# Mixer tail: the PE order of the second gate, slot transposes and head transposes, and the ACT/DVE shares of evacuating and splitting the SSM output

A Trainium2 kernel in raw Bass, reviewed for correctness before it was run.

## The reference

~~~python
import math
import jax, jax.numpy as jnp
from jax import lax
import numpy as np
D_MODEL = 1024
BATCH = 1
SEQ = 1024
DEPTH = 1
SSM_GROUP = 16
SSM_GROUPS = 32
SSM_WIDTH = SSM_GROUP * SSM_GROUPS
SSM_STATE = 64
HEAD_DIM = 64
HEADS_PER_GROUP = 8
ATTN_PATTERNS = ((128, 1), (512, 4), (2048, 16))
N_ATTN_GROUPS = 3
ATTN_WIDTH = HEADS_PER_GROUP * HEAD_DIM
QKV_WIDTH = N_ATTN_GROUPS * ATTN_WIDTH
QBLK = 128
IN_WIDTH = SSM_WIDTH + 3 * QKV_WIDTH + 2 * D_MODEL
SPLIT_POINTS = (SSM_WIDTH, SSM_WIDTH + QKV_WIDTH, SSM_WIDTH + 2 * QKV_WIDTH,
                SSM_WIDTH + 3 * QKV_WIDTH, SSM_WIDTH + 3 * QKV_WIDTH + D_MODEL)
N_EXPERTS = 64
TOP_K = 8
N_EXPERT_GROUPS = 8
TOPK_GROUPS = 4
EXPERT_HIDDEN = 256
SHARED_HIDDEN = 256
ROUTED_SCALE = 2.5
DISPATCH_BLK = 128
LN_EPS = 1e-5
DEEPNORM_ALPHA = (2 * DEPTH) ** 0.25
DEEPNORM_BETA = (8 * DEPTH) ** -0.25
kernel_name = "s5_dilated_attn_gated_moe_deepnorm"
def layer_norm(x, g, b):
    xf = x.astype(jnp.float32)
    mu = jnp.mean(xf, axis=-1, keepdims=True)
    var = jnp.mean(jnp.square(xf - mu), axis=-1, keepdims=True)
    y = (xf - mu) * lax.rsqrt(var + LN_EPS) * g.astype(jnp.float32) + b.astype(jnp.float32)
    return y.astype(x.dtype)
def swiglu(x, w_gate, w_up, w_down):
    return (jax.nn.silu(x @ w_gate) * (x @ w_up)) @ w_down
def s5_branch(u, lam_re, lam_im, log_dt, b_re, b_im, c_re, c_im, d_skip, w_glu):
    B, L, _ = u.shape
    f32 = jnp.float32
    lam = lax.complex(lam_re.astype(f32), lam_im.astype(f32))
    dt = jnp.exp(log_dt.astype(f32))[:, None]
    lam_bar = jnp.exp(lam * dt)
    b_bar = ((lam_bar - 1.0) / lam)[:, :, None] * lax.complex(b_re.astype(f32), b_im.astype(f32))
    c = lax.complex(c_re.astype(f32), c_im.astype(f32))
    ug = u.astype(f32).reshape(B, L, SSM_GROUPS, SSM_GROUP)
    bu = jnp.einsum('blgc,gpc->blgp', ug.astype(jnp.complex64), b_bar)
    a = jnp.broadcast_to(lam_bar, (1, L) + lam_bar.shape)
    def combine(e1, e2):
        a1, s1 = e1
        a2, s2 = e2
        return a1 * a2, a2 * s1 + s2
    _, states = lax.associative_scan(combine, (a, bu), axis=1)
    y = jnp.real(jnp.einsum('blgp,gcp->blgc', states, c)) + d_skip.astype(f32) * ug
    y = jax.nn.gelu(y.reshape(B, L, SSM_WIDTH))
    y = y * jax.nn.sigmoid(y @ w_glu.astype(f32))
    return y.astype(u.dtype)
def dilated_window_attention(q, k, v, window, dilation):
    B, L, H, Dh = q.shape
    steps = window // dilation
    n = L // dilation
    nb = -(-n // QBLK)
    pad = nb * QBLK - n
    def to_blocks(t):
        t = t.reshape(B, n, dilation, H, Dh).transpose(0, 2, 3, 1, 4)
        t = jnp.pad(t, ((0, 0), (0, 0), (0, 0), (0, pad), (0, 0)))
        return t.reshape(B, dilation, H, nb, QBLK, Dh)
    def with_prev(t):
        prev = jnp.pad(t, ((0, 0), (0, 0), (0, 0), (1, 0), (0, 0), (0, 0)))[:, :, :, :-1]
        return jnp.concatenate([prev, t], axis=4)
    qb = to_blocks(q)
    kc = with_prev(to_blocks(k))
    vc = with_prev(to_blocks(v))
    s = jnp.einsum('bdhnqc,bdhnkc->bdhnqk', qb, kc).astype(jnp.float32) * (HEAD_DIM ** -0.5)
    qi = jnp.arange(QBLK)[:, None]
    kj = jnp.arange(2 * QBLK)[None, :]
    dist = qi + QBLK - kj
    blk = jnp.arange(nb)[:, None, None]
    allowed = (dist >= 0) & (dist <= steps) & (blk * QBLK + kj - QBLK >= 0)
    s = jnp.where(allowed, s, -jnp.inf)
    m = jnp.max(s, axis=-1, keepdims=True)
    p = jnp.exp(s - m)
    denom = jnp.sum(p, axis=-1)
    o = jnp.einsum('bdhnqk,bdhnkc->bdhnqc', p, vc.astype(jnp.float32)) / denom[..., None]
    lse = m[..., 0] + jnp.log(denom)
    def from_blocks(t):
        t = t.reshape((B, dilation, H, nb * QBLK) + t.shape[5:])[:, :, :, :n]
        t = jnp.moveaxis(t, 3, 1)
        return t.reshape((B, L, H) + t.shape[4:])
    return from_blocks(o), from_blocks(lse)
def token_mixer(x, w_in, b_in, lam_re, lam_im, log_dt, b_re, b_im, c_re, c_im, d_skip,
                w_glu, w_br_ssm, w_br_attn, w_out):
    B, L, _ = x.shape
    proj = x @ w_in + b_in
    u, q, k, v, g_ssm, g_attn = jnp.split(proj, SPLIT_POINTS, axis=-1)
    y_ssm = s5_branch(u, lam_re, lam_im, log_dt, b_re, b_im, c_re, c_im, d_skip, w_glu) @ w_br_ssm
    q = q.reshape(B, L, N_ATTN_GROUPS, HEADS_PER_GROUP, HEAD_DIM)
    k = k.reshape(B, L, N_ATTN_GROUPS, HEADS_PER_GROUP, HEAD_DIM)
    v = v.reshape(B, L, N_ATTN_GROUPS, HEADS_PER_GROUP, HEAD_DIM)
    outs, lses = [], []
    for g, (window, dilation) in enumerate(ATTN_PATTERNS):
        o_g, lse_g = dilated_window_attention(q[:, :, g], k[:, :, g], v[:, :, g], window, dilation)
        outs.append(o_g)
        lses.append(lse_g)
    wts = jax.nn.softmax(jnp.stack(lses, axis=0), axis=0)
    y_attn = jnp.einsum('gblh,gblhc->blhc', wts, jnp.stack(outs, axis=0))
    y_attn = y_attn.reshape(B, L, ATTN_WIDTH).astype(x.dtype) @ w_br_attn
    merged = jax.nn.sigmoid(g_ssm) * y_ssm + jax.nn.sigmoid(g_attn) * y_attn
    return merged @ w_out
def moe_ffn(x, router_w, router_bias, w_gate, w_up, w_down, sh_gate, sh_up, sh_down):
    B, L, D = x.shape
    N = B * L
    x2 = x.reshape(N, D)
    scores = jax.nn.sigmoid((x2 @ router_w).astype(jnp.float32))
    sel = scores + router_bias.astype(jnp.float32)
    grp_score = lax.top_k(sel.reshape(N, N_EXPERT_GROUPS, N_EXPERTS // N_EXPERT_GROUPS), 2)[0].sum(-1)
    _, top_grp = lax.top_k(grp_score, TOPK_GROUPS)
    grp_mask = jax.nn.one_hot(top_grp, N_EXPERT_GROUPS).sum(axis=1) > 0
    expert_mask = jnp.repeat(grp_mask, N_EXPERTS // N_EXPERT_GROUPS, axis=1)
    _, idx = lax.top_k(jnp.where(expert_mask, sel, -jnp.inf), TOP_K)
    gates = jnp.take_along_axis(scores, idx, axis=1)
    gates = gates / jnp.sum(gates, axis=-1, keepdims=True) * ROUTED_SCALE
    nk = N * TOP_K
    flat_e = idx.reshape(nk)
    order = jnp.argsort(flat_e)
    sorted_e = flat_e[order]
    tok = (order // TOP_K).astype(jnp.int32)
    gate_sorted = gates.reshape(nk)[order]
    counts = jnp.bincount(flat_e, length=N_EXPERTS)
    start = jnp.cumsum(counts) - counts
    pad_counts = (counts + DISPATCH_BLK - 1) // DISPATCH_BLK * DISPATCH_BLK
    pad_end = jnp.cumsum(pad_counts)
    pad_start = pad_end - pad_counts
    dest = pad_start[sorted_e] + jnp.arange(nk, dtype=jnp.int32) - start[sorted_e]
    n_rows = nk + N_EXPERTS * DISPATCH_BLK
    n_blocks = n_rows // DISPATCH_BLK
    row_tok = jnp.zeros((n_rows,), jnp.int32).at[dest].set(tok)
    row_gate = jnp.zeros((n_rows,), jnp.float32).at[dest].set(gate_sorted)
    blk_e = jnp.minimum(jnp.searchsorted(pad_end, jnp.arange(n_blocks, dtype=jnp.int32) * DISPATCH_BLK,
                                         side='right'), N_EXPERTS - 1)
    def expert_block(acc, blk):
        e, rows, g = blk
        yb = swiglu(x2[rows], w_gate[e], w_up[e], w_down[e])
        return acc.at[rows].add(yb * g[:, None].astype(x2.dtype)), None
    routed, _ = lax.scan(expert_block, jnp.zeros_like(x2),
                         (blk_e, row_tok.reshape(n_blocks, DISPATCH_BLK),
                          row_gate.reshape(n_blocks, DISPATCH_BLK)))
    shared = swiglu(x2, sh_gate, sh_up, sh_down)
    return (routed + shared).reshape(B, L, D)
def setup_inputs(seed: int = 0) -> dict:
    key = jax.random.key(seed)
    ks = jax.random.split(key, 32)
    f32 = jnp.float32
    nrm = lambda k, shape, scale: jax.random.normal(k, shape, f32) * scale
    Dl = DEPTH
    lam_re = -0.5 + nrm(ks[3], (Dl, SSM_GROUPS, SSM_STATE), 0.01)
    lam_im = math.pi * jnp.arange(SSM_STATE, dtype=f32) + nrm(ks[4], (Dl, SSM_GROUPS, SSM_STATE), 0.01)
    log_dt = jax.random.uniform(ks[5], (Dl, SSM_GROUPS), f32, math.log(1e-3), math.log(1e-1))
    return {
        "x": nrm(ks[0], (BATCH, SEQ, D_MODEL), 1.0),
        "w_in": nrm(ks[1], (Dl, D_MODEL, IN_WIDTH), D_MODEL ** -0.5),
        "b_in": nrm(ks[2], (Dl, IN_WIDTH), 0.02),
        "ssm_lam_re": lam_re,
        "ssm_lam_im": lam_im,
        "ssm_log_dt": log_dt,
        "ssm_b_re": nrm(ks[6], (Dl, SSM_GROUPS, SSM_STATE, SSM_GROUP), (2 * SSM_GROUP) ** -0.5),
        "ssm_b_im": nrm(ks[7], (Dl, SSM_GROUPS, SSM_STATE, SSM_GROUP), (2 * SSM_GROUP) ** -0.5),
        "ssm_c_re": nrm(ks[8], (Dl, SSM_GROUPS, SSM_GROUP, SSM_STATE), (2 * SSM_STATE) ** -0.5),
        "ssm_c_im": nrm(ks[9], (Dl, SSM_GROUPS, SSM_GROUP, SSM_STATE), (2 * SSM_STATE) ** -0.5),
        "ssm_d": nrm(ks[10], (Dl, SSM_GROUPS, SSM_GROUP), 1.0),
        "w_glu": nrm(ks[11], (Dl, SSM_WIDTH, SSM_WIDTH), SSM_WIDTH ** -0.5),
        "w_br_ssm": nrm(ks[12], (Dl, SSM_WIDTH, D_MODEL), SSM_WIDTH ** -0.5 * DEEPNORM_BETA),
        "w_br_attn": nrm(ks[13], (Dl, ATTN_WIDTH, D_MODEL), ATTN_WIDTH ** -0.5 * DEEPNORM_BETA),
        "w_out": nrm(ks[14], (Dl, D_MODEL, D_MODEL), D_MODEL ** -0.5 * DEEPNORM_BETA),
        "ln1_g": 1.0 + nrm(ks[15], (Dl, D_MODEL), 0.02),
        "ln1_b": nrm(ks[16], (Dl, D_MODEL), 0.02),
        "router_w": nrm(ks[17], (Dl, D_MODEL, N_EXPERTS), D_MODEL ** -0.5),
        "router_bias": nrm(ks[18], (Dl, N_EXPERTS), 0.01),
        "exp_w_gate": nrm(ks[19], (Dl, N_EXPERTS, D_MODEL, EXPERT_HIDDEN), D_MODEL ** -0.5),
        "exp_w_up": nrm(ks[20], (Dl, N_EXPERTS, D_MODEL, EXPERT_HIDDEN), D_MODEL ** -0.5),
        "exp_w_down": nrm(ks[21], (Dl, N_EXPERTS, EXPERT_HIDDEN, D_MODEL), EXPERT_HIDDEN ** -0.5 * DEEPNORM_BETA),
        "sh_w_gate": nrm(ks[22], (Dl, D_MODEL, SHARED_HIDDEN), D_MODEL ** -0.5),
        "sh_w_up": nrm(ks[23], (Dl, D_MODEL, SHARED_HIDDEN), D_MODEL ** -0.5),
        "sh_w_down": nrm(ks[24], (Dl, SHARED_HIDDEN, D_MODEL), SHARED_HIDDEN ** -0.5 * DEEPNORM_BETA),
        "ln2_g": 1.0 + nrm(ks[25], (Dl, D_MODEL), 0.02),
        "ln2_b": nrm(ks[26], (Dl, D_MODEL), 0.02),
    }
def reference(x, w_in, b_in, ssm_lam_re, ssm_lam_im, ssm_log_dt, ssm_b_re, ssm_b_im, ssm_c_re, ssm_c_im,
              ssm_d, w_glu, w_br_ssm, w_br_attn, w_out, ln1_g, ln1_b, router_w, router_bias,
              exp_w_gate, exp_w_up, exp_w_down, sh_w_gate, sh_w_up, sh_w_down, ln2_g, ln2_b):
    for l in range(DEPTH):
        mix = token_mixer(x, w_in[l], b_in[l], ssm_lam_re[l], ssm_lam_im[l], ssm_log_dt[l],
                          ssm_b_re[l], ssm_b_im[l], ssm_c_re[l], ssm_c_im[l], ssm_d[l],
                          w_glu[l], w_br_ssm[l], w_br_attn[l], w_out[l])
        x = layer_norm(DEEPNORM_ALPHA * x + mix, ln1_g[l], ln1_b[l])
        ffn = moe_ffn(x, router_w[l], router_bias[l], exp_w_gate[l], exp_w_up[l], exp_w_down[l],
                      sh_w_gate[l], sh_w_up[l], sh_w_down[l])
        x = layer_norm(DEEPNORM_ALPHA * x + ffn, ln2_g[l], ln2_b[l])
    return x
_drawn_inputs = setup_inputs
def setup_inputs(seed=0):
    import zlib
    import numpy as np
    out = dict(_drawn_inputs(seed))
    spreads = {}
    factors = {'b_in': 3.845,
     'ssm_lam_re': 64.0,
     'ssm_lam_im': 25.8,
     'ssm_log_dt': 29.304,
     'ssm_b_re': 33.632,
     'ssm_b_im': 36.944,
     'ssm_c_re': 36.496,
     'ssm_c_im': 34.4,
     'ln2_g': 7.869,
     'ln2_b': 7.862}
    for name, (base, spread) in spreads.items():
        noise = np.random.default_rng([zlib.crc32(name.encode()), seed]).standard_normal(out[name].shape)
        drawn = base * np.exp(spread * noise) if base else spread * noise
        out[name] = __import__('jax').numpy.asarray(drawn.astype(out[name].dtype))
    for name, factor in factors.items():
        out[name] = (out[name] * factor).astype(out[name].dtype)
    return out
~~~

## The kernel before

This version passed the check below.

Parts that the change does not touch are left out, as marked.

~~~python
from contextlib import ExitStack
import numpy as np
import concourse.bass as bass
from concourse import mybir
F32 = mybir.dt.float32
F32R = mybir.dt.float32r
BF16 = mybir.dt.bfloat16
FP16 = mybir.dt.float16
I32 = mybir.dt.int32
ALU = mybir.AluOpType
ACT = mybir.ActivationFunctionType
AX = mybir.AxisListType
P = 128
D = 1024
L = 1024
KD = D // P
NT = L // P
SSM_W, SSM_C, SSM_G, SSM_N = 512, 16, 32, 64
PAIRS = SSM_G // 2
T = 8
NCH = L // T
KP0 = (T - 1) * SSM_C
NG, NH, DH = 3, 8, 64
HP = NH // 2
QKV = NG * NH * DH
IN_W = SSM_W + 3 * QKV + 2 * D
C_Q, C_K, C_V, C_GS, C_GA = SSM_W, SSM_W + QKV, SSM_W + 2 * QKV, SSM_W + 3 * QKV, SSM_W + 3 * QKV + D
NB_COL = IN_W // P
ROW = DH + 2
NE, EH = 64, 256
TOPK = 8
CAP = 160
REST = CAP - P
WIDTHS = (CAP, 144, P, 112, 96)
EMPTY = 2048.0
ITEMS = 192
NEG = -1.0e30
ROUND = 1.5 * 2.0 ** 23
ALPHA = 2.0 ** 0.25
LN_EPS = 1e-5
LO = 2.0 ** -3
class Chain:
# ... lines 43 to 58 left out
    def end_loop(self, turns):
        assert self.n == self.per_turn, (self.n, self.per_turn)
        self.base, self.n = self.before + turns * self.per_turn, 0
def mm3(eng, out, lh, ll, rh, rl, first, last):
    eng.matmul(out, lh, rh, start=first, stop=False, skip_group_check=True)
    eng.matmul(out, lh, rl, start=False, stop=False, skip_group_check=True)
    return eng.matmul(out, ll, rh, start=False, stop=last, skip_group_check=True)
class Memory:
# ... lines 67 to 73 left out
    def sb(self, name, shape, dt=F32):
        return self.stack.enter_context(self.nc.sbuf_tensor(name, shape, dt))
    def ps(self, name, shape, dt=F32):
        return self.stack.enter_context(self.nc.psum_tensor(name, shape, dt))
    def sem(self, name):
        self.sems.append(self.nc.alloc_semaphore(name))
# ... lines 80 to 116 left out
SIN = [(-1.0) ** (6 - j) / float(np.prod(np.arange(1.0, 14 - 2 * j))) / 4.0 ** (6 - j) / 2.0 for j in range(7)]
COS = [(-1.0) ** (6 - j) / float(np.prod(np.arange(1.0, 13 - 2 * j))) / 4.0 ** (6 - j) * 2.0 for j in range(7)]
# ... lines 119 to 187 left out
class FirstWeights:
    RAW, WR, TURNS = 3, 2, NG * HP
# ... lines 190 to 219 left out
def mixer_input(nc, m, cst, io, xT_hi, xT_lo, keep, scr, first):
    with ExitStack() as stack:
        a = Memory(nc, stack)
        x_cols = keep["x_cols"]
        RAW, WR = 2, 2
# ... lines 225 to 270 left out
        TURNS = SSM_G // 4
# ... lines 272 to 283 left out
        N_PAR, N_LAM = 5, 3
# ... lines 285 to 393 left out
        def opening_tensor(pe, fill):
            for k in range(KD):
                hi_lo = ((xT_hi, w_hi, x_hi_made, w_hi_made), (xT_hi, w_lo, None, w_lo_made), (xT_lo, w_hi, x_lo_made, None))
                if k == 0:
                    for n, (x, w, x_made, w_made) in enumerate(hi_lo):
# ... lines 399 to 408 left out
                for s in range(NT):
                    ins = mm3(pe, u_bank(s), xT_hi[:, k, s:L:NT], xT_lo[:, k, s:L:NT],
                              w_hi[:, k % WR, :], w_lo[:, k % WR, :], False, k == KD - 1)
                    if k == KD - 1:
# ... lines 413 to 455 left out
        def opening_scalar(act):
# ... lines 457 to 459 left out
            def high(k):
                act.wait_ge(ld_x[k], 16)
                act.activation(xT_hi[:, k, :], x_cols[:, k, :], ACT.Copy).then_inc(x_hi_made, 1)
            def reversed_powers():
                act.wait_ge(pow_ready, 1)
# ... lines 465 to 499 left out
        def opening_vector(dve):
# ... lines 501 to 508 left out
            def low(k):
                dve.wait_ge(x_hi_made, k + 1)
                dve.tensor_tensor(xT_lo[:, k, :], x_cols[:, k, :], xT_hi[:, k, :].bitcast(F32), ALU.subtract).then_inc(x_lo_made, 1)
            denominators(dve, ch)
            for k in range(KD):
# ... lines 514 to 536 left out
            def stage(it):
                if it >= 2:
                    dve.wait_ge(turned, it - 1)
                J = (P, 2, T, SSM_C)
# ... lines 541 to 559 left out
class LateBuffers:
    def __init__(self, nc):
        with ExitStack() as stack:
            t = Memory(nc, stack)
            both = lambda name, k, n=P: [t.sb(f"{name}_{part}", [P, k, n], F32R) for part in ("hi", "lo")]
            self.sig = t.sb("m_sig", [P, 2, L])
            ba = both("m_ba", 4)
# ... lines 567 to 576 left out
            self.bias = t.sb("m_bias", [P, 2])
            self.hi, self.lo = ([t_[part] for t_ in (gs, ga, bs, ba)] for part in range(2))
            self.raw = [gs_raw[:, :, :], ga_raw[:, :, :], b_raw[:, 0, :, :], b_raw[:, 1, :, :]]
        self.y_att = [self.sig[:, w, :].rearrange("p (s c) -> p s c", s=NT) for w in range(2)]
# ... lines 581 to 591 left out
def attention(nc, m, cst, io, xT_hi, xT_lo, keep, scr, first, late, merged, opening):
    with ExitStack() as stack:
        a = Memory(nc, stack)
        opening_sync, opening_tensor, opening_scalar, opening_vector, opening_pool = opening
        RAW, WR = 3, 2
        NBLK, NU, TURNS = 8, 16, NG * HP
        GU = NU * HP
# ... lines 599 to 633 left out
        s5_done, s5_evac = a.sem("s5_done"), a.sem("s5_evac")
        y_raw, y_tok, y_T = keep["ut_all"], keep["u_tok"], merged[:, 0:4, :]
        HALVES = 2 * HP
        s5_op = first.v_raw[:, :, :].rearrange("p a b -> p (a b)").rearrange("p (j n) -> p j n", j=2)
        PAIR_AT = (7, 15, 19, 23, 27, 31, 33, 36, 38, 41, 44, 46, 49, 51, 53, 55)
        LATE = 16 * (HP - 1)
# ... lines 640 to 671 left out
        def width(w):
            h, blk, h2 = unit(w)
            return 256 if has_before(h // HP, blk) else P
        def sp_load_v(sp, n):
            g, k = n // (2 * KD), n % KD
# ... lines 677 to 702 left out
        def pe_v_step(pe, g, half, k, banks):
            n = 2 * KD * g + KD * half + k
            pe.wait_ge(vw_lo_made, n + 1)
            for bank in banks:
                blk = 4 * half + bank
                if k == 0 and half:
                    pe.wait_ge(v_evac, NBLK * g + bank + 1)
                if k == 0 and not half and g:
                    if bank < 2:
                        pe.wait_ge(m_ready, GU * g - 1 + bank)
                    else:
                        pe.wait_ge((tc_even, tc_odd)[bank - 2], GU * g // 2)
                lhs = [tokens(x[:, k, :], g, blk) for x in (xT_hi, xT_lo)]
                ins = mm3(pe, ps_st[:, bank, :], lhs[0], lhs[1], w_hi[:, n % WR, :], w_lo[:, n % WR, :], k == 0, k == KD - 1)
                if k == KD - 1:
                    ins.then_inc(v_done, 1)
# ... lines 719 to 741 left out
        def sp_turn(sp, h):
            for half in range(2):
# ... lines 744 to 747 left out
                sp.wait_ge(p_ready, NU * h + 8 * (half + 1))
                sp_store(sp, h // HP, h % HP, half)
        def raw_of(n):
            return k_first if n == 1 else qk_raw
# ... lines 752 to 760 left out
        def dve_split(dve, n):
            which = n % 2
            dve.wait_ge(qk_hi_made, n + 1)
            hi = qk_hi[which].bitcast(F32)
            if which:
                ins = dve.tensor_tensor(qk_lo[which], raw_of(n), hi, ALU.subtract)
            else:
                ins = dve.scalar_tensor_tensor(out=qk_lo[which], in0=raw_of(n), scalar=-LO, in1=hi, op0=ALU.mult, op1=ALU.subtract)
            ins.then_inc(qk_lo_made, 1)
        def pe_project(pe, step, h):
# ... lines 771 to 777 left out
            for k in (2 * part, 2 * part + 1):
                ins = mm3(pe, ps_p[:, half, :], qk_hi[which][:, k, :], qk_lo[which][:, k, :],
                          xT_hi[:, k, 512 * half:512 * half + 512], xT_lo[:, k, 512 * half:512 * half + 512],
                          k == 0, k == KD - 1)
            if part == 3:
# ... lines 783 to 786 left out
        def act_high(act, h, which, half):
            n, g, two = 4 * h + 2 * which + half, h // HP, (q_two, k_two)[which][h % 2]
            if n == 0:
                act.wait_ge(bias_ready, 1)
# ... lines 791 to 799 left out
        def dve_low(dve, h, which, half):
            n, g, par = 4 * h + 2 * which + half, h // HP, h % 2
            for h2 in range(2):
                rows, other = rows_of(h2), rows_of(1 - h2)
# ... lines 804 to 813 left out
        def pe_score(pe, w):
            h, blk, h2 = unit(w)
            g, par, before = h // HP, h % 2, has_before(h // HP, blk)
            if w % NU == 0:
                pe.wait_ge(proj_lo, 8 * (h + 1))
# ... lines 819 to 836 left out
        def pe_values(pe, w):
            h, blk, h2 = unit(w)
            g, hp = divmod(h, HP)
            pe.wait_ge((tc_even, tc_odd)[w % 2], w // 2 + 1)
            if w % GU == 0:
# ... lines 842 to 852 left out
        EARLY = 3
# ... lines 854 to 880 left out
        def dve_max(dve, w):
            h, blk, h2 = unit(w)
            g, n = h // HP, width(w)
            if w % NU % 8 == 0 and 0 < h <= 2 * HP:
                dve.wait_ge(stored[w % NU // 8], 16 * h)
            elif w % NU % 8 == 0 and h:
                dve.wait_ge(o_used, 2 * (h - 2 * HP - 1) + w % NU // 8 + 1)
            if w >= 2:
                dve.wait_ge(t_ready, w - 1)
# ... lines 890 to 904 left out
        def dve_units(dve, g, chw):
            for w in range(GU * g, GU * (g + 1) + 2):
# ... lines 907 to 932 left out
                if own and h + 1 == TURNS and u == 15:
                    split_lo(dve, 1, 1)
                if own and h % HP == HP - 1 and h + 1 < TURNS and u in (5, 8):
                    dve_split_v(dve, 2 * KD * (g + 1) + u // 8)
        def act_exp(act, w):
# ... lines 938 to 949 left out
        def act_units(act, g):
            for w in range(GU * g, GU * (g + 1) + 1):
# ... lines 952 to 972 left out
                if own and h + 1 == TURNS and u == 14:
                    split_hi(act, 1, 1)
                if own and h % HP == HP - 1 and h + 1 < TURNS and u in (4, 7):
                    act_split_v(act, 2 * KD * (g + 1) + u // 7)
        def half_of(n):
            hp, half = divmod(n, 2)
            return hp, half, NU * (2 * HP + hp) + 8 * (half + 1)
        def sp_load_prev(sp, n):
            hp, half, _ = half_of(n)
# ... lines 982 to 985 left out
            for g in range(NG - 1):
                for j in range(2):
                    sp.wait_ge(stored[j], 16 * (HP * g + hp + 1))
                sp.dma_start(late.prev[:, n % 2, :, g, :],
                             scr["att"][g].rearrange("(p s) c -> p s c", s=NT)[:, 4 * half:4 * half + 4, 2 * ROW * hp:2 * ROW * hp + 2 * ROW]
# ... lines 991 to 1072 left out
            wts = weights(n)[3]
            prev, own = late.prev[:, n % 2], by_head(o_stage[:, 4 * half:4 * half + 4, :])[:, :, :, 0:DH]
            pool.wait_ge(wts_ready, n + 1)
            pool.wait_ge(o_evac, units)
            flat = prev.rearrange("p b g (h c) -> p b (g h) c", c=ROW)[:, :, :, 0:DH]
            ch.do(pool.tensor_tensor(own, own, wts[:, :, 2].unsqueeze(3).broadcast_to((P, 4, 2, DH)), ALU.mult))
            ch.do(pool.tensor_tensor(flat, flat, wts[:, :, 0:2].rearrange("p b g h -> p b (g h)").unsqueeze(3).broadcast_to((P, 4, 4, DH)), ALU.mult))
            ch.do(pool.tensor_tensor(flat[:, :, 0:2], flat[:, :, 0:2], own, ALU.add))
            pool.sem_inc(o_used, 1)
            ch.do(pool.tensor_tensor(flat[:, :, 0:2], flat[:, :, 0:2], flat[:, :, 2:4], ALU.add))
            pool.sem_inc(y_ready, 1)
        LAST_ORDER = (0, 1, 2, 3)
        NAMES = ("gs", "ga", "bs", "ba")
        KS, BANK = (KD, KD, 4, 4), (6, 4, 2, 0)
        raw, hi, lo, sig, bias = late.raw, late.hi, late.lo, late.sig, late.bias
        (y_hi, y_lo), (ya_hi, ya_lo) = late.y2, late.ya
        rhs = ((xT_hi, xT_lo), (xT_hi, xT_lo), late.y2, late.ya)
        ld_m, hi_made, lo_made, done = ([a.sem(f"m_{n}_{what}") for n in NAMES] for what in ("ld", "hi", "lo", "done"))
        gate_bias_ready, sig_made, prod_made, out_made, added = a.sem("m_gate_bias_ready"), [a.sem("m_sig0"), a.sem("m_sig1")], a.sem("m_prod_made"), a.sem("m_out"), a.sem("m_added")
        ld_glu, glu_hi_made, glu_lo_made = a.sem("ld_glu"), a.sem("glu_hi_made"), a.sem("glu_lo_made")
        gelu_made, y_turned, y_hi_made, y_lo_made = a.sem("gelu_made"), a.sem("y_turned"), a.sem("y_hi_made"), a.sem("y_lo_made")
        z_done, z_sig, y2_made, y2_hi_made, y2_split = (a.sem(n) for n in ("glu_z", "glu_sig", "glu_y2", "glu_y2_hi", "glu_y2_lo"))
        ld_y, ya_turned, ya_hi_made, ya_lo_made = [a.sem("ld_y0"), a.sem("ld_y1")], a.sem("ya_turned"), a.sem("ya_hi_made"), a.sem("ya_lo_made")
        z_out = y_tok.rearrange("p s c -> p (s c)").rearrange("p (k t) -> p k t", k=4)
        tile = lambda t, s: t[:, :, P * s:P * s + P]
        by_slot = lambda row, h: row.rearrange("p (t s) -> p s t", s=NT)[:, 4 * h:4 * h + 4, :]
        bank = lambda b: ps_all[:, b, :]
        four = lambda b: ps_all[:, b, :].rearrange("p (c t) -> p c t", c=4)
        part = lambda t, n: t[:, n % 4, 512 * (n // 4):512 * (n // 4) + 512]
        half = lambda h: slice(512 * h, 512 * h + 512)
        tokens_of_head = lambda t, hp, f: t[:, hp, half(f)]
        w_in = io["w_in"][0].rearrange("(q k) n -> q k n", k=KD)
        src = (lambda j: w_in[:, :, bass.ds(C_GS + P * j, P)], lambda j: w_in[:, :, bass.ds(C_GA + P * j, P)],
               lambda j: io["w_br_ssm"][0].rearrange("(c p) n -> p c n", p=P)[:, :, bass.ds(P * j, P)],
               lambda j: io["w_br_attn"][0].rearrange("(c p) n -> p c n", p=P)[:, :, bass.ds(P * j, P)])
        def sp_last_group(sp):
            for n in range(2):
                sp_load_prev(sp, n)
            for p in range(2):
                sp_load_op(sp, p)
            for w in range(GU):
                if w in (1, 9, 17, 25):
                    sp_load_qk(sp, 2 * TURNS - 4 + w // 8)
# ... lines 1116 to 1165 left out
            for j in range(KD - 2):
                for w in range(4):
                    sp.wait_ge(lo_made[w], j + 2)
                    load(sp, w, j + 2)
        def turns(eng, turn):
            with eng.Fori(1, KD - 1) as j:
                turn(eng, j, True)
            turn(eng, KD - 1, False)
        def pe_product(pe, w, h):
            for k in range(KS[w]):
                ins = mm3(pe, bank(BANK[w] + h), hi[w][:, k, :], lo[w][:, k, :], rhs[w][0][:, k, half(h)], rhs[w][1][:, k, half(h)],
                          k == 0, k == KS[w] - 1)
            ins.then_inc(done[w], 1)
        def pe_turn(pe, j, more):
            for w in range(4):
                pe.wait_ge(lo_made[w], j + 1)
                pe.wait_ge(sig_made[w] if w < 2 else (prod_made, out_made)[w - 2], 2 * j)
                for h in range(2):
                    pe_product(pe, w, h)
        def pe_turn_heads(pe, i):
            pe.wait_ge(ld_y[i % 2], 16 * (i // 2 + 1))
            if i:
                pe.wait_ge(ya_lo_made, 2 * i)
            for f in range(2):
                for c in range(4):
                    ins = pe.transpose(ps_all[:, f, P * c:P * c + P], late.y_att[i % 2][:, 4 * f + c, :], ident[:, :])
                ins.then_inc(ya_turned, 1)
        def pe_first_gate(pe, k):
            if k == 0:
                pe.wait_ge(lo_made[0], 1)
            for h in range(2):
                ins = mm3(pe, bank(BANK[0] + h), hi[0][:, k, :], lo[0][:, k, :], xT_hi[:, k, half(h)], xT_lo[:, k, half(h)], k == 0, k == KD - 1)
                if k == KD - 1:
                    ins.then_inc(done[0], 1)
        def pe_turn_slot(pe, s):
            pe.wait_ge(gelu_made, s + 1)
            if s >= 4:
                pe.wait_ge(y_lo_made, s - 3)
            for c in range(4):
                ins = pe.transpose(ps_all[:, s % 4, P * c:P * c + P], y_tok[:, s, P * c:P * c + P], ident[:, :])
            ins.then_inc(y_turned, 1)
        def pe_tail(pe):
            pe.wait_ge(lo_made[1], 1)
            pe.wait_ge(o_evac, GU * NG)
            pe.wait_ge(s5_evac, PAIRS)
            pe.wait_ge(m_ready, GU * NG)
            for k in range(KD):
                for h in range(2):
                    ins = mm3(pe, bank(BANK[1] + h), hi[1][:, k, :], lo[1][:, k, :], xT_hi[:, k, half(h)], xT_lo[:, k, half(h)], k == 0, k == KD - 1)
                    if k == KD - 1:
                        ins.then_inc(done[1], 1)
                if k >= 1:
                    pe_turn_slot(pe, k - 1)
            pe_turn_slot(pe, NT - 1)
            pe.wait_ge(glu_lo_made, 4)
            pe.wait_ge(y_lo_made, NT)
            for n in range(8):
                if n >= 2:
                    pe.wait_ge(z_sig, n - 1)
                c, cols = n % 4, half(n // 4)
                for k in range(4):
                    ins = mm3(pe, bank(2 + n % 2), late.glu_hi[:, k, P * c:P * c + P], late.glu_lo[:, k, P * c:P * c + P],
                              y_hi[:, k, cols], y_lo[:, k, cols], k == 0, k == 3)
                ins.then_inc(z_done, 1)
                if n == 1:
                    pe_turn_heads(pe, 0)
            pe.wait_ge(lo_made[2], 1)
            pe.wait_ge(z_sig, 8)
            for h in range(2):
                pe.wait_ge(y2_split, 4 * h + 4)
                pe_product(pe, 2, h)
                pe_turn_heads(pe, h + 1)
            pe_turn_heads(pe, 3)
            pe.wait_ge(lo_made[3], 1)
            pe.wait_ge(ya_lo_made, 8)
            for h in range(2):
                pe_product(pe, 3, h)
            turns(pe, pe_turn)
        def split_hi(act, w, n):
            act.wait_ge(ld_m[w], 16 * n)
            act.activation(hi[w][:, :, :], raw[w], ACT.Copy).then_inc(hi_made[w], 1)
        def split_lo(dve, w, n):
            dve.wait_ge(hi_made[w], n)
            dve.tensor_tensor(lo[w][:, :, :], raw[w], hi[w][:, :, :].bitcast(F32), ALU.subtract).then_inc(lo_made[w], 1)
        def act_gate(act, w, j, h):
            act.wait_ge(done[w], 2 * j + h + 1)
            act.activation(sig[:, w, half(h)], bank(BANK[w] + h), ACT.Sigmoid, bias=bias[:, w:w + 1]).then_inc(sig_made[w], 1)
        def act_turn(act, j, more):
            act.wait_ge(gate_bias_ready, j + 1)
            for w in range(4):
                if w < 2:
                    for h in range(2):
                        act.wait_ge(prod_made if w == 0 else added, 2 * j if w == 0 else j)
                        act_gate(act, w, j, h)
                if more:
                    act.wait_ge(done[w], 2 * j + 2)
                    split_hi(act, w, j + 2)
        def act_heads(act, i):
            hp = LAST_ORDER[i]
            for f in range(2):
                act.wait_ge(ya_turned, 2 * i + f + 1)
                act.activation(tokens_of_head(ya_hi, hp, f), bank(f), ACT.Copy).then_inc(ya_hi_made, 1)
        def act_tail(act):
            act_shift(act, HALVES - 1)
            act.wait_ge(s5_evac, PAIRS)
            act.wait_ge(o_ready, GU * NG)
            for s in range(NT):
                act.activation(y_tok[:, s, :].rearrange("p (g c) -> p g c", c=SSM_C),
                               y_raw.rearrange("p (g t c) -> p t g c", t=T, c=SSM_C)[:, s], ACT.Gelu_apprx_tanh).then_inc(gelu_made, 1)
            act.wait_ge(s_ready, GU * NG)
            act.wait_ge(s5_done, PAIRS)
            for s in range(NT):
                act.wait_ge(y_turned, s + 1)
                act.activation(tile(y_hi, s), four(s % 4), ACT.Copy).then_inc(y_hi_made, 1)
            for n in range(12):
                if n < 8:
                    act.wait_ge(z_done, n + 1)
                    act.activation(part(z_out, n), bank(2 + n % 2), ACT.Sigmoid).then_inc(z_sig, 1)
                if n == 2:
                    act.wait_ge(done[0], 2)
                    split_hi(act, 0, 2)
                if n >= 4:
                    if n == 8:
                        act.wait_ge(z_done, 8)
                    act.wait_ge(y2_made, n - 3)
                    act.activation(part(y_hi, n - 4), part(y_T, n - 4), ACT.Copy).then_inc(y2_hi_made, 1)
                if n in (5, 7):
                    split_hi(act, 2 + n // 6, 1)
            for i in range(HP):
                act_heads(act, i)
            act.wait_ge(gate_bias_ready, 1)
            for w in range(2):
                for h in range(2):
                    act_gate(act, w, 0, h)
            for w in (1, 2, 3):
                act.wait_ge(done[w], 2)
                split_hi(act, w, 2)
            turns(act, act_turn)
        def dve_heads(dve, i):
            hp = LAST_ORDER[i]
            for f in range(2):
                dve.wait_ge(ya_hi_made, 2 * i + f + 1)
                dve.tensor_tensor(tokens_of_head(ya_lo, hp, f), bank(f), tokens_of_head(ya_hi, hp, f).bitcast(F32), ALU.subtract).then_inc(ya_lo_made, 1)
        def dve_products(dve, j, more):
            whole = merged[:, bass.ds(j, 1), :].rearrange("p o t -> p (o t)")
            slots = lambda h: bank(h).rearrange("p (s t) -> p s t", s=4)
            dve.wait_ge(sig_made[0], 2 * j + 2)
            for h in range(2):
                dve.wait_ge(done[2], 2 * j + h + 1)
                out = merged[:, bass.ds(j, 1), :].rearrange("p o (t s) -> p (o s) t", s=NT)[:, 4 * h:4 * h + 4, :]
                dve.tensor_tensor(out, slots(BANK[2] + h), by_slot(sig[:, 0, :], h), ALU.mult).then_inc(prod_made, 1)
            if more:
                split_lo(dve, 2, j + 2)
            dve.wait_ge(sig_made[1], 2 * j + 2)
            for h in range(2):
                dve.wait_ge(done[3], 2 * j + h + 1)
                dve.tensor_tensor(by_slot(sig[:, 1, :], h), slots(BANK[3] + h), by_slot(sig[:, 1, :], h), ALU.mult).then_inc(out_made, 1)
            dve.wait_ge(out_made, 2 * j + 2)
            dve.wait_ge(prod_made, 2 * j + 2)
            dve.tensor_tensor(whole, whole, sig[:, 1, :], ALU.add).then_inc(added, 1)
            if more:
                split_lo(dve, 3, j + 2)
        def dve_turn(dve, j, more):
            for w in range(2):
                if more:
                    split_lo(dve, w, j + 2)
            dve_products(dve, j, more)
        def dve_tail(dve, chw):
            dve_weights(dve, chw, HALVES - 1)
            dve.wait_ge(gelu_made, NT)
            dve.wait_ge(glu_lo_made, 4)
            for s in range(NT):
                dve.wait_ge(y_hi_made, s + 1)
                dve.tensor_copy(tile(y_T, s), four(s % 4))
                dve.tensor_tensor(tile(y_lo, s), four(s % 4), tile(y_hi, s).bitcast(F32), ALU.subtract).then_inc(y_lo_made, 1)
            dve.wait_ge(y_lo_made, NT)
            for n in range(12):
                if n < 8:
                    dve.wait_ge(z_sig, n + 1)
                    dve.tensor_tensor(part(y_T, n), part(y_T, n), part(z_out, n), ALU.mult).then_inc(y2_made, 1)
                if n == 2:
                    split_lo(dve, 0, 2)
                if n >= 4:
                    dve.wait_ge(y2_hi_made, n - 3)
                    dve.tensor_tensor(part(y_lo, n - 4), part(y_T, n - 4), part(y_hi, n - 4).bitcast(F32), ALU.subtract).then_inc(y2_split, 1)
                if n in (5, 7):
                    split_lo(dve, 2 + n // 6, 1)
            for i in range(HP):
                dve_heads(dve, i)
            split_lo(dve, 1, 2)
            dve_products(dve, 0, True)
            turns(dve, dve_turn)
        with nc.Block() as block:
            @block.sync
            def _(sp):
                opening_sync(sp)
                sp_load_bias(sp, 0)
                sp_load_qk(sp, 2)
                for g in range(NG):
                    for n in range(2 * KD * g + RAW, 2 * KD * (g + 1)):
                        sp_load_v(sp, n)
                        if n == RAW:
                            sp_load_qk(sp, 3)
                    if g + 1 < NG:
                        sp_load_bias(sp, g + 1)
                        for n in range(2 * KD * (g + 1), 2 * KD * (g + 1) + RAW):
                            sp_load_v(sp, n)
                    if g < NG - 1:
                        for h in range(HP * g, HP * (g + 1)):
                            sp_turn(sp, h)
                            if h == 1:
# ... lines 1377 to 1445 left out
            def _(pool):
# ... lines 1447 to 1456 left out
                with pool.Fori(2, NCH + 1) as k:
                    ch.loop(k - 2, 4)
                    now = lambda lo, hi: st[:, lo:hi, bass.ds(k, 1)]
                    before = st[:, :, bass.ds(k - 1, 1)].rearrange("p a o -> p (a o)").unsqueeze(1).broadcast_to((P, 2, 2 * PAIRS))
                    col = lambda j, lo, hi: scan_prod[:, j, lo:hi].unsqueeze(2)
                    ch.do(pool.tensor_tensor(scan_prod[:, :, :], fac[:, :, :], before, ALU.mult))
                    ch.do(pool.tensor_tensor(now(0, 2 * PAIRS), now(0, 2 * PAIRS), col(0, 0, 2 * PAIRS), ALU.add))
# ... lines 1464 to 1480 left out
class ItemRows:
    def __init__(self, m, merged, scr):
# ... lines 1483 to 1487 left out
        with ExitStack() as first:
            early = Memory(m.nc, first)
            self.act = [early.sb("act_" + n, [P, KD, L], F32R) for n in ("hi", "lo")]
        self.raw = [[m.sb(f"w_raw_{j}{w}", [P, 2048])[:, :] for w in range(3)] for j in range(2)]
        self.x_main = [m.sb(f"x_main_{j}", [P, D])[:, :] for j in range(2)]
# ... lines 1493 to 1572 left out
def project_and_route(nc, m, cst, io, merged, it, scr):
    with ExitStack() as stack:
# ... lines 1575 to 1587 left out
        SHARES = (4, 5, 0, 1, 2, 3, 6, 7)
        slot_at = lambda i: (0, 1, 2, 3)[i % 4]
        logits_T = x_in[0][0:NE, :]
        part_w = lambda t, i: t[:, 2 * i:2 * i + 2, :].rearrange("p a b -> p (a b)").rearrange("p (k n) -> p k n", k=KD)
        hi, lo = [part_w(w_hi, i) for i in range(2)], [part_w(w_lo, i) for i in range(2)]
        d_hi, d_lo = w_hi[:, 4:6, :], w_lo[:, 4:6, :]
        h_hi, h_lo = w_hi[:, 6:8, :], w_lo[:, 6:8, :]
# ... lines 1595 to 1602 left out
        SUM, NEG_MEAN, SQUARES, ROOT, SCALE, EPS = range(6)
        cell = lambda s, j: agg[:, s, j:j + 1]
        W = (P, NT, NE)
# ... lines 1606 to 1620 left out
        NX = (L - 1) // CAP
        over, big, place = a.sb("rt_over", [NE, NX]), a.sb("rt_big", [NE, NX]), a.sb("rt_place", [NE, NX])
        NC = len(WIDTHS)
# ... lines 1624 to 1632 left out
        ps_pos, ps_cnt, ps_tab, ps_it = ps_l[:, 1, :], ps_l[:, 0, 0:32], ps_t[:, 1, :], ps_t[:, 0, 0:16]
        names = ("m_hi", "m_lo", "wo_hi", "wo_lo", "done", "read", "eps", "summed", "centred", "squared", "root", "ready",
                 "ld_rows", "turned", "x_hi", "x_lo", "ld_r", "ld_b", "ld_d", "r_hi", "r_lo", "sh_hi", "sh_lo",
                 "logits_done", "logits_copied", "r_done", "score", "mask", "pos_done", "cnt_done", "over", "place_done",
                 "place_ready", "tab_done", "tab_ready", "gates", "pieces", "gu_done", "silu", "h", "h_hi", "h_lo", "dn_done", "acc",
                 "zeros", "zeros_out", "rt_patterns", "dve_ch", "pool_ch", "dve_idx")
        (mh, ml, wh, wl, done, read, eps_ready, summed, centred, squared, root, ready,
         ld_rows, turned, x_hi_made, x_lo_made, ld_r, ld_b, ld_d, r_hi_made, r_lo_made, sh_hi_made, sh_lo_made,
         logits_done, logits_copied, r_done, score_ready, mask_ready, pos_done, cnt_done, over_ready, place_done,
# ... lines 1642 to 1754 left out
        def routing_tensor(pe):
            def product(s, j):
                pair = s if s < 4 else s % 2
                for hf in range(2):
                    ins = mm3(pe, ps[:, pair, hf, :], act_hi[:, j, P * s:P * s + P], act_lo[:, j, P * s:P * s + P],
                              w_hi[:, j, 512 * hf:512 * hf + 512], w_lo[:, j, 512 * hf:512 * hf + 512], j == 0, j == KD - 1)
                if j == KD - 1:
                    ins.then_inc(done, 1)
            def turn_rows(n):
                s, half = divmod(n, 2)
# ... lines 1765 to 1773 left out
            def logits(half):
# ... lines 1775 to 1779 left out
                for k in range(KD):
                    ins = mm3(pe, ps_l[0:NE, half, :], r_hi[:, k, :], r_lo[:, k, :], act_hi[:, k, cols], act_lo[:, k, cols],
                              k == 0, k == KD - 1)
                ins.then_inc(logits_done, 1)
            def gate_up(n, which=(0, 1)):
# ... lines 1785 to 1789 left out
                for w in which:
                    pe.wait_ge(sh_lo_made, w + 1)
                    for k in range(KD):
                        ins = mm3(pe, ps_s[:, 2 * (n % 2) + w, :], hi[w][:, k, P * c:P * c + P], lo[w][:, k, P * c:P * c + P],
                                  act_hi[:, k, cols], act_lo[:, k, cols], k == 0, k == KD - 1)
                if 1 in which:
                    ins.then_inc(gu_done, 1)
            def down(s):
                if s >= 2:
                    pe.wait_ge(acc_ready, s - 1)
                tile = slice(P * SHARES[s], P * SHARES[s] + P)
                for half in range(2):
                    for c in range(2):
                        ins = mm3(pe, ps_s[:, 2 * (s % 2) + half, :], h_hi[:, c, tile], h_lo[:, c, tile],
                                  d_hi[:, c, 512 * half:512 * half + 512], d_lo[:, c, 512 * half:512 * half + 512], c == 0, c == 1)
                ins.then_inc(dn_done, 1)
# ... lines 1806 to 1859 left out
        def routing_scalar(act):
# ... lines 1861 to 1878 left out
            def rows_hi(s):
                for n in (2 * s, 2 * s + 1):
                    act.wait_ge(turned, n + 1)
                    if n == 0:
                        act.wait_ge(done, 4)
                    act.activation(act_hi[:, 4 * (n % 2):4 * (n % 2) + 4, P * s:P * s + P],
                                   ps_t[:, n % 2, :].rearrange("p (k t) -> p k t", k=4), ACT.Copy).then_inc(x_hi_made, 1)
# ... lines 1886 to 1897 left out
            statistics(6)
            split_hi(0, hi[0], raw[0], ld_sh[0])
            rows_hi(5)
            statistics(7)
# ... lines 1902 to 1906 left out
            rows_hi(7)
            split_hi(1, hi[1], raw[1], ld_sh[1])
            act.wait_ge(logits_done, 2)
            act.activation(logits_T[:, 512:1024], ps_l[0:NE, 1, :], ACT.Copy).then_inc(logits_copied, 1)
# ... lines 1911 to 1923 left out
        def routing_vector(dve):
# ... lines 1925 to 1934 left out
            def residual(s):
                dve.wait_ge(ld_x[slot_of[s]], 16 * (1 + slot_of[:s].count(slot_of[s])))
                dve.wait_ge(done, s + 1)
                pair = s if s < 4 else s % 2
                dve.scalar_tensor_tensor(out=rows(s), in0=rows(s), scalar=ALPHA, in1=ps[:, pair].rearrange("p h n -> p (h n)"),
# ... lines 1940 to 1982 left out
            rows_lo(5)
            split_lo(0, lo[0], raw[0], hi[0])
            normal(7)
            rows_lo(6)
            rows_lo(7)
            split_lo(1, lo[1], raw[1], hi[1])
            def share(n):
                dve.wait_ge(silu_made, n + 1)
# ... lines 1991 to 2007 left out
            G = (P, NT, 8, 8)
# ... lines 2009 to 2128 left out
def experts(nc, m, cst, io, scr, it, ln2, merged, out, routing):
    with ExitStack() as stack:
        a = Memory(nc, stack)
        QD = D // 4
        GATE, UP, DOWN = range(3)
# ... lines 2134 to 2169 left out
        RESTS = [width for width in WIDTHS if width > P]
# ... lines 2171 to 2173 left out
        with nc.Block() as block:
# ... lines 2175 to 2303 left out
            def _(act):
                routing_scalar(act)
                def split_hi(j, uses):
                    act.wait_ge(ld[j][DOWN], 16 * uses)
                    for piece in range(2):
                        act.activation(piece_of(hi[j], piece), piece_of(raw[j][DOWN], piece), ACT.Copy).then_inc(hi_made, 1)
                def rows_in(n, width):
                    act.wait_ge(turned, 2 * n + 1)
# ... lines 2312 to 2404 left out
class OutputNorm:
# ... lines 2406 to 2413 left out
    SUM, NEG_MEAN, SQUARES, ROOT, SCALE, EPS = range(6)
# ... lines 2415 to 2499 left out
def kernel(**inputs):
# ... lines 2501 to 2504 left out
    for name, value in inputs.items():
# ... lines 2506 to 2517 left out
        io[name] = nc.dram_tensor("in_" + name, arr.shape, mybir.dt.from_np(arr.dtype), kind="ExternalInput").ap()
    columns = {"x_cols": np.ascontiguousarray(np.asarray(inputs["x"]).reshape(L, P, KD).transpose(2, 1, 0)),
               "b_in_cols": np.ascontiguousarray(np.asarray(inputs["b_in"]).reshape(NB_COL, P).T)}
    for name, arr in columns.items():
        arrays["in_" + name] = arr
        io[name] = nc.dram_tensor("in_" + name, arr.shape, mybir.dt.from_np(arr.dtype), kind="ExternalInput").ap()
    out = nc.dram_tensor("out_0", (1, L, D), F32, kind="ExternalOutput").ap()
    scr = {"c_op": nc.dram_tensor("scr_c_op", (P, 2 * PAIRS, 2 * P), F32).ap(),
           "k_op": nc.dram_tensor("scr_k_op", (P, SSM_G, P), F32).ap(),
           "k_pad": nc.dram_tensor("scr_k_pad", (SSM_C, SSM_G, KP0 + P), F32).ap(),
           "att": nc.dram_tensor("scr_att", (NG - 1, L, NH * ROW), F32).ap(),
           "y": nc.dram_tensor("scr_y", (L, NH * DH), F32).ap(),
           "x1": nc.dram_tensor("scr_x1", (L + CAP, D), F32).ap(),
           "acc": nc.dram_tensor("scr_acc", (L + CAP, D), F32).ap()}
# ... lines 2532 to 2535 left out
~~~

## The change

The change shortens the tail between attention and the merge loop. Slot transposes are issued twice as densely. The last two k-steps of the second gate are held back to fill PE time while the gated SSM output is being split. ScalarE takes over the plain copy into `y_T` for odd slots, counted by a new semaphore `y_odd_kept`, so VectorE has less to evacuate. The first head's evacuation moves into the GLU loop, and head transposes wait per bank instead of per head.

~~~diff
--- before.py
+++ after.py
@@ -1090,8 +1090,9 @@
         ld_m, hi_made, lo_made, done = ([a.sem(f"m_{n}_{what}") for n in NAMES] for what in ("ld", "hi", "lo", "done"))
         gate_bias_ready, sig_made, prod_made, out_made, added = a.sem("m_gate_bias_ready"), [a.sem("m_sig0"), a.sem("m_sig1")], a.sem("m_prod_made"), a.sem("m_out"), a.sem("m_added")
         ld_glu, glu_hi_made, glu_lo_made = a.sem("ld_glu"), a.sem("glu_hi_made"), a.sem("glu_lo_made")
         gelu_made, y_turned, y_hi_made, y_lo_made = a.sem("gelu_made"), a.sem("y_turned"), a.sem("y_hi_made"), a.sem("y_lo_made")
+        y_odd_kept = a.sem("y_odd_kept")
         z_done, z_sig, y2_made, y2_hi_made, y2_split = (a.sem(n) for n in ("glu_z", "glu_sig", "glu_y2", "glu_y2_hi", "glu_y2_lo"))
         ld_y, ya_turned, ya_hi_made, ya_lo_made = [a.sem("ld_y0"), a.sem("ld_y1")], a.sem("ya_turned"), a.sem("ya_hi_made"), a.sem("ya_lo_made")
         z_out = y_tok.rearrange("p s c -> p (s c)").rearrange("p (k t) -> p k t", k=4)
         tile = lambda t, s: t[:, :, P * s:P * s + P]
@@ -1183,11 +1184,11 @@
                 for h in range(2):
                     pe_product(pe, w, h)
         def pe_turn_heads(pe, i):
             pe.wait_ge(ld_y[i % 2], 16 * (i // 2 + 1))
-            if i:
-                pe.wait_ge(ya_lo_made, 2 * i)
             for f in range(2):
+                if i:
+                    pe.wait_ge(ya_lo_made, 2 * (i - 1) + f + 1)
                 for c in range(4):
                     ins = pe.transpose(ps_all[:, f, P * c:P * c + P], late.y_att[i % 2][:, 4 * f + c, :], ident[:, :])
                 ins.then_inc(ya_turned, 1)
         def pe_first_gate(pe, k):
@@ -1200,24 +1201,28 @@
         def pe_turn_slot(pe, s):
             pe.wait_ge(gelu_made, s + 1)
             if s >= 4:
                 pe.wait_ge(y_lo_made, s - 3)
+                if s % 2:
+                    pe.wait_ge(y_odd_kept, s // 2 - 1)
             for c in range(4):
                 ins = pe.transpose(ps_all[:, s % 4, P * c:P * c + P], y_tok[:, s, P * c:P * c + P], ident[:, :])
             ins.then_inc(y_turned, 1)
+        HELD = KD - 2
+        def pe_second_gate(pe, k, h):
+            ins = mm3(pe, bank(BANK[1] + h), hi[1][:, k, :], lo[1][:, k, :], xT_hi[:, k, half(h)], xT_lo[:, k, half(h)], k == 0, k == KD - 1)
+            if k == KD - 1:
+                ins.then_inc(done[1], 1)
         def pe_tail(pe):
             pe.wait_ge(lo_made[1], 1)
             pe.wait_ge(o_evac, GU * NG)
             pe.wait_ge(s5_evac, PAIRS)
             pe.wait_ge(m_ready, GU * NG)
-            for k in range(KD):
+            for k in range(HELD):
                 for h in range(2):
-                    ins = mm3(pe, bank(BANK[1] + h), hi[1][:, k, :], lo[1][:, k, :], xT_hi[:, k, half(h)], xT_lo[:, k, half(h)], k == 0, k == KD - 1)
-                    if k == KD - 1:
-                        ins.then_inc(done[1], 1)
-                if k >= 1:
-                    pe_turn_slot(pe, k - 1)
-            pe_turn_slot(pe, NT - 1)
+                    pe_second_gate(pe, k, h)
+                    if 1 <= 2 * k + h <= NT:
+                        pe_turn_slot(pe, 2 * k + h - 1)
             pe.wait_ge(glu_lo_made, 4)
             pe.wait_ge(y_lo_made, NT)
             for n in range(8):
                 if n >= 2:
@@ -1229,14 +1234,20 @@
                 ins.then_inc(z_done, 1)
                 if n == 1:
                     pe_turn_heads(pe, 0)
             pe.wait_ge(lo_made[2], 1)
+            pe.wait_ge(z_sig, 7)
+            pe.wait_ge(y2_split, 4)
+            pe_product(pe, 2, 0)
+            pe_turn_heads(pe, 1)
+            for k in range(HELD, KD):
+                for h in range(2):
+                    pe_second_gate(pe, k, h)
+            pe_turn_heads(pe, 2)
+            pe_turn_heads(pe, 3)
             pe.wait_ge(z_sig, 8)
-            for h in range(2):
-                pe.wait_ge(y2_split, 4 * h + 4)
-                pe_product(pe, 2, h)
-                pe_turn_heads(pe, h + 1)
-            pe_turn_heads(pe, 3)
+            pe.wait_ge(y2_split, 8)
+            pe_product(pe, 2, 1)
             pe.wait_ge(lo_made[3], 1)
             pe.wait_ge(ya_lo_made, 8)
             for h in range(2):
                 pe_product(pe, 3, h)
@@ -1264,8 +1275,9 @@
             hp = LAST_ORDER[i]
             for f in range(2):
                 act.wait_ge(ya_turned, 2 * i + f + 1)
                 act.activation(tokens_of_head(ya_hi, hp, f), bank(f), ACT.Copy).then_inc(ya_hi_made, 1)
+        SPLIT_AT = {4: (0, 1), 5: (2,), 6: (3,), 8: (4,), 9: (5,), 10: (6,), 11: (7,)}
         def act_tail(act):
             act_shift(act, HALVES - 1)
             act.wait_ge(s5_evac, PAIRS)
             act.wait_ge(o_ready, GU * NG)
@@ -1276,23 +1288,26 @@
             act.wait_ge(s5_done, PAIRS)
             for s in range(NT):
                 act.wait_ge(y_turned, s + 1)
                 act.activation(tile(y_hi, s), four(s % 4), ACT.Copy).then_inc(y_hi_made, 1)
+                if s % 2:
+                    act.activation(tile(y_T, s), four(s % 4), ACT.Copy).then_inc(y_odd_kept, 1)
             for n in range(12):
                 if n < 8:
                     act.wait_ge(z_done, n + 1)
                     act.activation(part(z_out, n), bank(2 + n % 2), ACT.Sigmoid).then_inc(z_sig, 1)
                 if n == 2:
                     act.wait_ge(done[0], 2)
                     split_hi(act, 0, 2)
-                if n >= 4:
-                    if n == 8:
-                        act.wait_ge(z_done, 8)
-                    act.wait_ge(y2_made, n - 3)
-                    act.activation(part(y_hi, n - 4), part(y_T, n - 4), ACT.Copy).then_inc(y2_hi_made, 1)
+                for m in SPLIT_AT.get(n, ()):
+                    act.wait_ge(z_done, 4 if m < 4 else 8)
+                    act.wait_ge(y2_made, m + 1)
+                    act.activation(part(y_hi, m), part(y_T, m), ACT.Copy).then_inc(y2_hi_made, 1)
                 if n in (5, 7):
                     split_hi(act, 2 + n // 6, 1)
-            for i in range(HP):
+                if n == 7:
+                    act_heads(act, 0)
+            for i in range(1, HP):
                 act_heads(act, i)
             act.wait_ge(gate_bias_ready, 1)
             for w in range(2):
                 for h in range(2):
@@ -1335,23 +1350,27 @@
             dve.wait_ge(gelu_made, NT)
             dve.wait_ge(glu_lo_made, 4)
             for s in range(NT):
                 dve.wait_ge(y_hi_made, s + 1)
-                dve.tensor_copy(tile(y_T, s), four(s % 4))
+                if s % 2 == 0:
+                    dve.tensor_copy(tile(y_T, s), four(s % 4))
                 dve.tensor_tensor(tile(y_lo, s), four(s % 4), tile(y_hi, s).bitcast(F32), ALU.subtract).then_inc(y_lo_made, 1)
             dve.wait_ge(y_lo_made, NT)
+            dve.wait_ge(y_odd_kept, NT // 2)
             for n in range(12):
                 if n < 8:
                     dve.wait_ge(z_sig, n + 1)
                     dve.tensor_tensor(part(y_T, n), part(y_T, n), part(z_out, n), ALU.mult).then_inc(y2_made, 1)
                 if n == 2:
                     split_lo(dve, 0, 2)
-                if n >= 4:
-                    dve.wait_ge(y2_hi_made, n - 3)
-                    dve.tensor_tensor(part(y_lo, n - 4), part(y_T, n - 4), part(y_hi, n - 4).bitcast(F32), ALU.subtract).then_inc(y2_split, 1)
+                for m in SPLIT_AT.get(n, ()):
+                    dve.wait_ge(y2_hi_made, m + 1)
+                    dve.tensor_tensor(part(y_lo, m), part(y_T, m), part(y_hi, m).bitcast(F32), ALU.subtract).then_inc(y2_split, 1)
                 if n in (5, 7):
                     split_lo(dve, 2 + n // 6, 1)
-            for i in range(HP):
+                if n == 7:
+                    dve_heads(dve, 0)
+            for i in range(1, HP):
                 dve_heads(dve, i)
             split_lo(dve, 1, 2)
             dve_products(dve, 0, True)
             turns(dve, dve_turn)
~~~

## The check

The check is the build for the chip, then a run in the instruction-level simulator with its race detector on. The run must end, and the outputs must be finite and agree with the reference within bounds. The ways it can end:

A. it passes
B. a data race: two accesses to the same memory (SBUF, PSUM or DRAM) that nothing orders, a PSUM bank conflict among them
C. a semaphore race: a wait that different increments can meet, or an increment or clear that is not ordered with a wait and can change what the wait sees
D. deadlock or hang: instructions wait on each other for ever, whether the build finds the cycle, the simulator stops, or the run times out
E. NaN or inf turns up in an output or on the way
F. wrong values: finite, but they differ from the reference by more than the check allows
G. a read of memory that was never written or still holds another tile's data, or an access out of bounds
H. the build refuses the kernel: no space, an operand or instruction that the hardware rules do not allow, or a check of the builder such as low-precision accumulation
I. the chip stops the program with an error

## The review, before the run

**Slot transposes, banks 0 to 3.** PE writes bank `s % 4`. ACT reads it for `y_hi`, and on odd slots reads it again for `y_T`. DVE reads it for `y_lo`, and on even slots also for `y_T`.
- Reuse inside the slot loop is covered. Slot 5 waits for `y_lo_made` 2 and `y_odd_kept` 1, which is slot 1. Slot 7 waits for 4 and 2, which is slot 3.
- On even slots the DVE copy precedes the `y_lo` instruction that increments, so `y_lo_made` covers it.
- `1 <= 2 * k + h <= NT` issues slots 0 to 7 exactly once, all before k = 5.

**Leaving the slot loop.** The GLU products reuse banks 2 and 3 through `bank(2 + n % 2)`. Before n = 0 and n = 1, PE waits only for `pe.wait_ge(glu_lo_made, 4)` and `pe.wait_ge(y_lo_made, NT)`.
- Bank 2 last held slot 6. That slot is even, and its DVE copy comes before `y_lo_made` 7, so it is safe.
- Bank 3 last held slot 7, which is odd. ACT issues `y_hi(7)`, increments `y_hi_made` to 8, and only then issues `act.activation(tile(y_T, s), four(s % 4), ACT.Copy).then_inc(y_odd_kept, 1)`.
- DVE needs only `y_hi_made` 8 to finish `y_lo(7)` and raise `y_lo_made` to 8. PE can then pass its wait while ACT's second read of bank 3 is still outstanding.
- The largest `y_odd_kept` value PE ever waits for is 2. The wait for `NT // 2` exists on DVE alone. `z_sig` is first waited for at n = 2.
- So the n = 1 product writes bank 3 with nothing ordering it after ACT's read. The twelve matmuls of n = 0 make a real clash unlikely in time, but they are not an ordering edge.
- Bank 1 in `pe_turn_heads(pe, 0)` is safe: the slot 5 copy precedes `y_hi(7)` in ACT order.

**ACT and DVE on one bank.** After `y_hi_made` for an odd slot, ACT's `y_T` copy and DVE's `y_lo` subtract read the same bank with no order between them. The Trainium skill's page "PSUM — Partial Sum Buffer" counts two engines reading one bank and quadrant at once as a collision. Whether the detector reports read against read is uncertain, but this is a second hazard of the same kind.

**`y_T` in `merged`.** Odd and even slots are disjoint columns. DVE waits for `y_odd_kept` 4 before the multiply. DVE also waits for `glu_lo_made` 4 before writing `y_T`, while ACT has no such wait. If the raw GLU weights lie there, that is another gap; the code that would show it is omitted.

**`SPLIT_AT`.** Indices 0 to 7 each appear once and in order, so `y2_made` m+1 and `y2_hi_made` m+1 match. Parts below 4 overwrite half 0 after `z_done` 4, and the others overwrite half 1 after 8. Safe.

**Product 2.** Half 0 uses bank 2 after `z_sig` 7 (n = 6) and `y2_split` 4, which DVE reaches at n = 6. Half 1 uses bank 3 after `z_sig` 8 and `y2_split` 8. Safe.

**Heads.** Head i, bank f waits for `ya_lo_made` 2(i-1)+f+1, the exact previous reader. ACT and DVE both place head 0 after n = 7, and PE issued its transposes after n = 1. No cycle.

**Second gate.** k = 0 to 5 and then 6 and 7 accumulate in banks 4 and 5, which nothing else uses in between. `done[1]` reaches 2 before ACT needs it. PE's waits before it raises `done[1]` to 2 need no work that depends on `done[1]`. No deadlock.

**Names and numerics.** The loop variable `m` is local to `act_tail` and `dve_tail`, which do not use the outer `m`. An ACT Copy of fp32 replaces a DVE copy, so values are unchanged.

Least trusted place: the entry to the GLU products, where bank 3 passes from slot 7 to n = 1.

A 13%, B 79%, C 2%, D 2%, E 0%, F 1%, G 1%, H 1%, I 1%.

Forecast: B

## The result

The version failed with a data race.

~~~text
RaceCondition: Single-core race (core 0)
WRITE(merged) without proper synchronization with prior op READ(merged) which is Activation instruction #531, but this WRITE is only synchronized with Activation instructions through #530.
Prior Instruction I-6758 : ACT Activation out=[dt.float32@merged_set+5120:[[8192, 128], [1, 512]]] in=[dt.float32@merged_set+32:[[8192, 128], [128, 32], [1, 16]], 0, 1, 0] func=ActivationFunctionType.Gelu_apprx_tanh  update:S[gelu_made]++1
Current Instruction I-6770 : ACT Activation out=[dt.float32@merged_set+128:[[8192, 128], [1024, 4], [1, 128]]] in=[dt.float32@ps_mixer_set+512:[[4096, 128], [1, 512]], 0, 1, 0] func=ActivationFunctionType.Copy  update:S[y_odd_kept]++1
~~~

## The repair

A later version passed the same check. Against the failing version:

~~~diff
--- before.py
+++ after.py
@@ -1196,20 +1196,18 @@
                 pe.wait_ge(lo_made[0], 1)
             for h in range(2):
                 ins = mm3(pe, bank(BANK[0] + h), hi[0][:, k, :], lo[0][:, k, :], xT_hi[:, k, half(h)], xT_lo[:, k, half(h)], k == 0, k == KD - 1)
                 if k == KD - 1:
                     ins.then_inc(done[0], 1)
         def pe_turn_slot(pe, s):
             pe.wait_ge(gelu_made, s + 1)
             if s >= 4:
                 pe.wait_ge(y_lo_made, s - 3)
-                if s % 2:
-                    pe.wait_ge(y_odd_kept, s // 2 - 1)
             for c in range(4):
                 ins = pe.transpose(ps_all[:, s % 4, P * c:P * c + P], y_tok[:, s, P * c:P * c + P], ident[:, :])
             ins.then_inc(y_turned, 1)
         HELD = KD - 2
         def pe_second_gate(pe, k, h):
             ins = mm3(pe, bank(BANK[1] + h), hi[1][:, k, :], lo[1][:, k, :], xT_hi[:, k, half(h)], xT_lo[:, k, half(h)], k == 0, k == KD - 1)
             if k == KD - 1:
                 ins.then_inc(done[1], 1)
         def pe_tail(pe):
@@ -1280,23 +1278,24 @@
         def act_tail(act):
             act_shift(act, HALVES - 1)
             act.wait_ge(s5_evac, PAIRS)
             act.wait_ge(o_ready, GU * NG)
             for s in range(NT):
                 act.activation(y_tok[:, s, :].rearrange("p (g c) -> p g c", c=SSM_C),
                                y_raw.rearrange("p (g t c) -> p t g c", t=T, c=SSM_C)[:, s], ACT.Gelu_apprx_tanh).then_inc(gelu_made, 1)
             act.wait_ge(s_ready, GU * NG)
             act.wait_ge(s5_done, PAIRS)
+            act.wait_ge(gelu_made, NT)
             for s in range(NT):
                 act.wait_ge(y_turned, s + 1)
-                act.activation(tile(y_hi, s), four(s % 4), ACT.Copy).then_inc(y_hi_made, 1)
                 if s % 2:
                     act.activation(tile(y_T, s), four(s % 4), ACT.Copy).then_inc(y_odd_kept, 1)
+                act.activation(tile(y_hi, s), four(s % 4), ACT.Copy).then_inc(y_hi_made, 1)
             for n in range(12):
                 if n < 8:
                     act.wait_ge(z_done, n + 1)
                     act.activation(part(z_out, n), bank(2 + n % 2), ACT.Sigmoid).then_inc(z_sig, 1)
                 if n == 2:
                     act.wait_ge(done[0], 2)
                     split_hi(act, 0, 2)
                 for m in SPLIT_AT.get(n, ()):
                     act.wait_ge(z_done, 4 if m < 4 else 8)
~~~

## Which parts matter

Each of these was run through the same check:

- only the part of the repair at lines 1205 to 1206 (from `if s % 2:`) of the failing version: failed with a data race, as before
- only the part of the repair at lines 1289 to 1294 (from `for s in range(NT):`) of the failing version: passed the check

## Why

**The fault.** The change moves half of the `y_T` writes from VectorE to ScalarE but leaves behind a wait that protected them. `y_T` is `merged[:, 0:4, :]` and `y_raw` is `keep["ut_all"]`. The tool message shows that both lie in the first 4096 elements of `merged_set`.

**Reading the message.**
- The prior instruction is a Gelu with input `merged_set+32:[[8192, 128], [128, 32], [1, 16]]`. In `y_raw.rearrange("p (g t c) -> p t g c", ...)[:, s]` a slot starts at 16·s, so offset 32 is s = 2. Its output, 5120 = 4096 + 512·2, agrees.
- The current instruction writes `merged_set+128:[[8192, 128], [1024, 4], [1, 128]]` and updates `y_odd_kept`. That is `tile(y_T, s)` at s = 1, since P·1 = 128. Its input at `ps_mixer_set+512` fits the second 512-column bank.
- The Gelu for slot 2 reads elements 128·g + 32 to 128·g + 47. The copy writes 1024·c + 128 to 1024·c + 255. For g = 8c + 1 the read range lies inside the written range, so groups 1, 9, 17 and 25 overlap.

**What ordered the two.** Before the slot 1 copy, ACT has waited for `y_turned` 2. PE raised that after `pe.wait_ge(gelu_made, s + 1)`, which is 2 at s = 1. This proves the Gelus of slots 0 and 1 complete and no more, hence "only synchronized with Activation instructions through #530" when slot 2 is #531. The checker does not count program order on ACT as completion.

In the version before, ACT wrote only `y_hi` in this loop. VectorE wrote `y_T`, after `dve.wait_ge(gelu_made, NT)`, so all eight reads of `y_raw` were done. (`y_hi_made`, raised on ACT after the Gelus, covers them for VectorE too.) That wait still stands in `dve_tail`, but it says nothing about ACT's own writes.

**The repair.** `act.wait_ge(gelu_made, NT)` before the slot loop gives ACT's writes the same guarantee. It is a real ordering edge, and by reading it is what removes the reported race.

The passing part at 1289 to 1294 also moves the odd `y_T` copy in front of the `y_hi` copy. That order makes `y_hi_made` cover both ACT reads of the bank, since a wait on a later ACT increment counts for the earlier ACT instructions (the message's "through #530" is in those terms). Two further things follow by reading:
- DVE's `y_lo` subtract no longer runs unordered beside ACT's second read of the same bank.
- PE's `y_lo_made` NT wait now also covers slot 7's read of bank 3 before the GLU product n = 1.

In the failing version neither of these was ordered.

The lines at 1205 to 1206 have nothing to do with the reported race: taking them out alone failed as before. After the swap they are redundant, because `y_lo_made` already covers the odd copy. The passing part run kept them.

**Not settled.** The wait without the swap, and the swap without the wait, were not run. So no run shows whether the bank hazards would have been reported once the first race was gone. ACT has no `glu_lo_made` wait in the repaired version either, and that version passes.

## On a chip

For the reported pair, harm on a chip is unlikely but not excluded: the Trainium skill's TensorE page calls ScalarE strict FIFO, so the Gelus start before the copy, while its page "ScalarE: Activation LUTs" measures only about 93 ns of overlap between back-to-back ACTIVATEs; nothing shown measures a same-engine write after read on ACT. The unordered ACT and DVE reads of one bank on odd slots, which the repair's swap also orders, are the greater danger, since the page "PSUM — Partial Sum Buffer" reports error 1004 and wrong data for two engines reading one bank and quadrant together.

## The review in hindsight

The letter was right, but the race named was not the one reported. The review placed the fault at bank 3 before GLU product n = 1. That gap is real by reading, and the repair's swap closes it, but the check stopped earlier, at the first odd slot.

The step that went wrong is the paragraph on `y_T`: "Odd and even slots are disjoint columns." That sentence is true, but the paragraph did not compare the `y_T` writes with the Gelus' reads of `y_raw`. It then noticed that "DVE also waits for `glu_lo_made` 4 before writing `y_T`, while ACT has no such wait", but passed over the line directly above it, `dve.wait_ge(gelu_made, NT)`.

That line was visible and telling. DVE's first `y_T` write needs `y_hi_made` 1 for its data; a separate wait for all eight Gelus suggests that `y_T` or `y_lo` overwrites something the later Gelus read. The visible candidate is `y_raw`. The overlap itself is laid out in omitted lines, but the wait pointed at it.

The remark on ACT and DVE reading one bank was sound by reading and is also covered by the swap.

## What to carry to other kernels

When a write moves from one engine to another, list every wait the old engine held before it and carry each one over or show what replaces it. A wait for more than the immediate data needs, such as all eight slots before writing the first, may guard an alias. An engine's own earlier reads count too: this race detector did not accept program order on ScalarE as completion of an earlier read. When one engine reads a bank twice, put the semaphore that releases the bank on the last read.
